# A change to a kernel

A Trainium2 kernel in Tile. Each change is traced through the code before it is run; then its result is given, and at the end why.

## The inputs

From the reference program:

~~~python
D_MODEL = 1024
BATCH = 1
SEQ = 1024
DEPTH = 1
PLE_DIM = 256
NORM_EPS = 1e-6
S5_WIDTH = 512
S5_GROUP = 16
S5_GROUPS = S5_WIDTH // S5_GROUP
S5_STATE = 64
S5_DT_MIN = 1e-3
S5_DT_MAX = 1e-1
LRU_WIDTH = 1280
LRU_HEADS = 10
LRU_HEAD_DIM = LRU_WIDTH // LRU_HEADS
LRU_C = 8.0
CONV_WIDTH = 4
IN_SPLITS = (
    S5_WIDTH,
    2 * S5_WIDTH,
    2 * S5_WIDTH + LRU_WIDTH,
    2 * S5_WIDTH + 2 * LRU_WIDTH,
    2 * S5_WIDTH + 2 * LRU_WIDTH + D_MODEL,
)
IN_COLS = 2 * S5_WIDTH + 2 * LRU_WIDTH + 2 * D_MODEL
kernel_name = 'hybrid_s5_rglru_gated_parallel'
~~~

The reference program's inputs, by name, type and shape:

~~~text
x: float32 [1, 1024, 1024]
p: float32 [1, 1, 1024, 256]
g_pre: float32 [1, 1024]
w_in: float32 [1, 1024, 5632]
s5_a_re: float32 [1, 32, 64]
s5_a_im: float32 [1, 32, 64]
s5_log_dt: float32 [1, 32]
s5_b_re: float32 [1, 32, 64, 16]
s5_b_im: float32 [1, 32, 64, 16]
s5_c_re: float32 [1, 32, 16, 64]
s5_c_im: float32 [1, 32, 16, 64]
s5_d: float32 [1, 512]
w_glu: float32 [1, 512, 1024]
w_bs: float32 [1, 512, 1024]
conv_w: float32 [1, 4, 1280]
conv_b: float32 [1, 1280]
lru_w_a: float32 [1, 10, 128, 128]
lru_b_a: float32 [1, 1280]
lru_w_x: float32 [1, 10, 128, 128]
lru_b_x: float32 [1, 1280]
lru_lambda: float32 [1, 1280]
w_bl: float32 [1, 1280, 1024]
w_out: float32 [1, 1024, 1024]
g_post: float32 [1, 1024]
w_ple: float32 [1, 256, 1024]
w_ple_gate: float32 [1, 1024, 1024]
~~~

## The kernel

This version passes the check below. Parts that the changes do not touch are left out, as marked.

~~~python
import math
from contextlib import ExitStack
import concourse.bass as bass
import concourse.tile as tile
from concourse import mybir
from concourse._compat import with_exitstack
from concourse.masks import make_identity
F32 = mybir.dt.float32
F32R = mybir.dt.float32r
I32 = mybir.dt.int32
AF = mybir.ActivationFunctionType
ALU = mybir.AluOpType
PSUM = bass.MemoryType.PSUM
DRAM = bass.MemoryType.DRAM
P = 128
NT = 1024
HT = 512
ND = 8
NS = 4
NL = 10
EPS = 1e-6
MAGIC = 12582912.0
# ... lines 23 to 25 left out
TWO_PI = (6.28125, 0.0019340515136718750, 1.2552365660667419e-06, -4.6957524e-10)
CPAR = (("g_pre", 8), ("g_post", 8), ("lam", 10), ("b_a", 10), ("b_x", 10), ("conv_b", 10), ("conv_w", 40))
SPAR = (("a_re", 16), ("a_im", 16), ("log_dt", 16), ("d_skip", 32),
        ("b_re", 256), ("b_im", 256), ("c_re", 256), ("c_im", 256))
PARTS = ("A11", "S2", "A12", "S3", "S1", "A22", "S4")
PARTS_EARLY_12 = ("A11", "S2", "A12", "S1", "S3", "S4", "A22")
def weight_plan():
# ... lines 33 to 37 left out
    def cut(c):
        for o in range(0, c[1], 4):
            quads.append(("plain", c, o, min(4, c[1] - o)))
    def col(name, m, ks):
        return [(name, k, m) for k in ks]
    def plain(names):
        for o in range(0, len(names), 8):
            cut(chunk(names[o:o + 8]))
    def pairs(name, rows, nk, gates=None, parts=PARTS):
        h = nk // 2
        lo, hi = range(h), range(h, nk)
        c0 = chunk([b for ks in (lo, hi) for r in rows for b in col(name, r[0], ks)])
        c1 = chunk([b for ks in (lo, hi) for r in rows for b in col(name, r[1], ks)])
        for n, part in enumerate(parts):
            quads.append((part, c0, c1, 4))
            if n == 0 and gates is not None:
# ... lines 54 to 61 stand in the diff
        pairs("w_in", [(8 + m, 18 + m)], ND, m - 1 if m else None, PARTS_EARLY_12)
    pairs("w_in", [(6, 7)], ND, NL - 1)
    for d in range(ND):
        if d == 3:
            for js in ((0, 2), (1, 3)):
                pairs("w_glu", [(4 + j, j) for j in js], NS)
        if d == 0:
            for ks in (range(0, 4), range(4, 8), range(8, 10)):
                plain(col("w_bl", 0, ks) + col("w_bl", 1, ks))
        elif d > 1:
            for ks in (range(0, 8), range(8, 10)):
                plain(col("w_bl", d, ks))
    for d in range(0, ND, 4):
        pairs("w_bs", [(d, d + 1), (d + 2, d + 3)], NS)
    lo, hi = range(4), range(4, 8)
    for cs in ([chunk(col("w_out", m, ks) + col("w_out", m + 1, ks))
                for g in (0, 4) for ks in (lo, hi) for m in (g, g + 2)],
               [chunk(col("w_ple_gate", m, range(ND))) for m in range(ND)]):
        for _ in range(2):
            for c in cs:
# ... lines 82 to 84 left out
class Weights:
    RING = 6
    RAW = 4
    def __init__(self, ctx, tc, src):
        self.nc = tc.nc
        self.src = src
        self.rawp = ctx.enter_context(tc.tile_pool(name="wraw", bufs=self.RAW))
        self.tmp = ctx.enter_context(tc.tile_pool(name="wtmp", bufs=1))
        self.ring = ctx.enter_context(tc.tile_pool(name="wring", bufs=self.RING))
        self.raws = {}
        self.live = [[], []]
# ... lines 96 to 100 left out
        self.pos = 0
    def load(self, c):
        if c[1] == 2:
            t = self.tmp.tile([P, 2 * P], F32, tag="rawg", name=f"wraw{self.loads}")
        else:
            t = self.rawp.tile([P, 8 * P], F32, tag="raw", name=f"wraw{self.loads}")
# ... lines 107 to 109 left out
    def fetch(self, upto):
        while self.fetched <= min(upto, len(QUADS) - 1):
            q = QUADS[self.fetched]
            need = 2 if q[0] == "A11" else 1 if q[0] == "plain" and q[2] == 0 else 0
            small = need == 1 and q[1][1] == 2
            live = self.live[small] = [i for i in self.live[small] if i >= len(self.done)]
            if need + len(live) > (1 if small else self.RAW):
                return
            if need:
                last = self.fetched + (6 if need == 2 else 1 if q[1][1] > 4 else 0)
                last += need == 2 and self.fetched + 1 < len(QUADS) and QUADS[self.fetched + 1][0] == "plain"
                live += [last] * need
                self.raws[self.fetched] = [self.load(c) for c in q[1:1 + need]]
            elif q[0] == "plain":
                self.raws[self.fetched] = self.raws[self.fetched - 1]
            self.fetched += 1
    def sum(self, upto):
        G = self.nc.gpsimd
        while len(self.ready) <= min(upto, len(QUADS) - 1):
            i = len(self.ready)
            self.fetch(i)
            q = QUADS[i]
            s = self.sums
            def add(name, a, b, op, into=None):
                if into is None:
                    s[name] = self.tmp.tile([P, HT], F32, tag=name, name=f"w{name}_{i}")
                else:
                    s[name] = s[into]
                G.tensor_tensor(s[name], s[a], s[b], op)
            if q[0] == "plain":
                _, c, o, n = q
                self.ready.append((self.raws[i][0][:, o * P:(o + n) * P], n))
                continue
            if q[0] == "A11":
                r0, r1 = self.raws[i]
                s.update(A11=r0[:, :HT], A12=r0[:, HT:], A21=r1[:, :HT], A22=r1[:, HT:])
            elif q[0] == "S2":
                add("S1", "A21", "A22", ALU.add)
                add("S2", "S1", "A11", ALU.subtract)
            elif q[0] == "S3":
                add("S3", "A11", "A21", ALU.subtract, "A21")
            elif q[0] == "S4":
                add("S4", "A12", "S2", ALU.subtract, "S2")
            self.ready.append((s[q[0]], 4))
    def make(self, upto):
        nc = self.nc
        while len(self.done) <= min(upto, len(QUADS) - 1):
            i = len(self.done)
            self.sum(i)
            src, n = self.ready[i]
            t = self.ring.tile([P, 2, 4, P], F32R, tag="q", name=f"wq{i}")
            hi = t[:, 0].rearrange("p b m -> p (b m)")[:, :n * P]
            lo = t[:, 1].rearrange("p b m -> p (b m)")[:, :n * P]
            nc.scalar.activation(hi, src, AF.Copy)
            nc.gpsimd.tensor_tensor(lo, src, hi.bitcast(F32), ALU.subtract)
            self.done.append(t)
    def next(self):
        self.make(self.pos)
        t = self.done[self.pos]
        n = QUADS[self.pos][3]
        self.pos += 1
        return [(t[:, 0, b, :], t[:, 1, b, :]) for b in range(n)]
    def ahead(self):
        n = self.pos + self.RING - 2
        self.make(n)
        self.fetch(n + 8)
        self.sum(n + 2)
@with_exitstack
def tile_hybrid_trunk(
    ctx: ExitStack,
    tc: tile.TileContext,
    x: bass.AP,
    p: bass.AP,
    w: bass.AP,
    cpar: bass.AP,
    spar: bass.AP,
    out: bass.AP,
):
    nc = tc.nc
    V, S, G, T = nc.vector, nc.scalar, nc.gpsimd, nc.tensor
    const = ctx.enter_context(tc.tile_pool(name="const", bufs=1))
    dram = ctx.enter_context(tc.tile_pool(name="dram", bufs=1, space=DRAM))
    pp = ctx.enter_context(tc.tile_pool(name="pp", bufs=6, space=PSUM))
    px = ctx.enter_context(tc.tile_pool(name="px", bufs=2, space=PSUM))
    W = Weights(ctx, tc, w)
    pages = ctx.enter_context(tc.tile_pool(name="pages", bufs=1))
    page_pool = {i: pages for i in range(14)}
    def page(i, name, dt=F32R):
        return page_pool[i].tile([P, 2 * NT], dt, tag=f"pg{i}", name=name)
    ple_d = dram.tile([ND, P, NT], F32, name="ple_d")
    sgl_d = dram.tile([ND, P, NT], F32, name="sgl_d")
    sgs_d = dram.tile([ND, P, NT], F32, name="sgs_d")
    sil_d = dram.tile([NS, P, NT], F32, name="sil_d")
    ms_d = dram.tile([ND, P, NT], F32, name="ms_d")
    yl_d = dram.tile([NL, P, NT], F32, name="yl_d")
    u_d = dram.tile([NS, 8, 16, 8, P], F32, name="u_d")
    y_d = dram.tile([NS, 8, 16, 8, P], F32, name="y_d")
# ... lines 207 to 212 left out
    ident = cst([P, P], "ident")
    make_identity(nc, ident)
    halfpi = cst([P, 1], "halfpi", math.pi / 2)
    cp_t = cst([P, sum(n for _, n in CPAR)], "cp_t")
    sp8 = cst([P, NL], "sp8")
    nsp8 = cst([P, NL], "nsp8")
    cp = {}
    o = 0
    for nm, n in CPAR:
        cp[nm] = cp_t[:, o:o + n]
        o += n
    gpre, gpost, conv_w, conv_b, b_a, b_x = (
        cp[n] for n in ("g_pre", "g_post", "conv_w", "conv_b", "b_a", "b_x"))
    HALF = [slice(0, HT), slice(HT, NT)]
    def split(hi, lo, src, eng=None):
        S.activation(hi, src, AF.Copy)
        (eng or V).tensor_tensor(lo, src, hi.bitcast(F32), ALU.subtract)
    def three(ps, wb, xb, start, stop, more=False):
        (wh, wl), (xh, xl) = wb, xb
        T.matmul(ps, wh, xh, start=start, stop=False, skip_group_check=more)
        T.matmul(ps, wh, xl, start=False, stop=False, skip_group_check=more)
        T.matmul(ps, wl, xh, start=False, stop=stop, skip_group_check=more)
    def bank(name):
        return pp.tile([P, HT], F32, tag="pp", name=name)
    bg = []
    def tick():
        for g in list(bg):
            if next(g, bg) is bg:
                bg.remove(g)
    def drain():
        while bg:
            tick()
    def plain(nk, rhs, name, halves=(0, 1), wblocks=None):
        ps = {h: bank(f"ps_{name}_{h}") for h in halves}
        k = 0
        while k < nk:
            if wblocks is None:
                W.ahead()
            for wb in (wblocks or W.next()):
                for h in halves:
                    three(ps[h], wb, rhs(k, h), k == 0, k == nk - 1)
                k += 1
# ... lines 255 to 270 stand in the diff
                tick()
        return ps
    def strassen(ops, kh, npr, pool, name, dest, done, early_12=False, post=lambda: None):
        rng = range(npr)
        def run(op, banks, start):
            W.ahead()
            q = W.next()
            for i in rng:
                for k in range(kh):
                    three(banks[i], q[i * kh + k], ops[op](k), start and k == 0, k == kh - 1, not start)
            tick()
        def banks(n):
            return [bank(f"{name}{n}{i}") for i in rng]
        xs = banks("X")
        run("B11", xs, True)
        u2 = pool if isinstance(pool, list) else [
            pool.tile([P, HT], F32, tag=f"u2{i}", name=f"{name}u2{i}", bufs=2 if npr == 1 else 1) for i in rng]
        for i in rng:
            S.activation(u2[i], xs[i], AF.Copy)
        post()
        ys = banks("Y")
        run("T2", ys, True)
# ... lines 293 to 295 left out
        run("B21", xs, False)
        for i in rng:
            done(i, "11", xs[i])
        post()
        mid = [("T3", banks("Z"), "21", "T4"), ("T1", banks("W"), "12", "B22")]
# ... lines 301 to 303 left out
        for n, (op, bs, _, _) in enumerate(mid):
# ... lines 305 to 310 left out
        for n, (_, bs, which, op) in enumerate(mid):
# ... lines 312 to 318 left out
    def build_ops(q, ops, lo_eng):
        q11, q12, q21, q22 = q
        split(*ops["B11"], q11, lo_eng())
        split(*ops["B22"], q22, lo_eng())
        yield
        V.tensor_tensor(q11, q12, q11, ALU.subtract)
        V.tensor_tensor(q12, q22, q12, ALU.subtract)
        V.tensor_tensor(q22, q22, q11, ALU.subtract)
        split(*ops["T2"], q22, lo_eng())
        yield
        split(*ops["B21"], q21, lo_eng())
        V.tensor_tensor(q21, q21, q22, ALU.subtract)
        split(*ops["T3"], q12, lo_eng())
        yield
        split(*ops["T1"], q11, lo_eng())
        split(*ops["T4"], q21, lo_eng())
        yield
    def tok_rstd(pool, ssq, n, name, res, diag=None):
        nch = n // P
        ps = px.tile([P, HT], F32, tag="px", name=f"pst_{name}")
        for c in range(nch):
            T.matmul(ps[:, c:c + 1], ssq[:, c * P:(c + 1) * P], ones[:, 0:1], start=True, stop=True)
        yield
        v = pool.tile([P, 4, ND], F32, tag="rs", name=f"rs_{name}")
        var, r, t, sd = (v[:, i, :nch] for i in range(4))
        V.tensor_scalar(var, ps[:, :nch], 1.0 / (ND * P), EPS, ALU.mult, ALU.add)
        S.activation(sd, var, AF.Sqrt)
        V.reciprocal(r, sd)
        V.tensor_tensor(t, r, r, ALU.mult)
        V.tensor_tensor(t, t, var, ALU.mult)
        V.tensor_scalar(t, t, -0.5, 1.5, ALU.mult, ALU.add)
        V.tensor_tensor(r, r, t, ALU.mult)
        if diag is None:
            diag = pool.tile([P, nch * P], F32, tag="diag", name=f"diag_{name}")
        diag = diag.rearrange("p (c t) -> p c t", c=nch)
        for h in range(n // HT):
# ... lines 355 to 368 stand in the diff
        V.tensor_scalar(kf, x0, LOG2E, MAGIC, ALU.mult, ALU.add)
        V.tensor_scalar(kf, kf, MAGIC, None, ALU.subtract)
        V.scalar_tensor_tensor(x0, kf, -LN2_HI, x0, ALU.mult, ALU.add)
# ... lines 372 to 380 stand in the diff
        V.tensor_scalar(q, sc, 0.5, None, ALU.subtract)
        V.tensor_tensor(m1, m1, q, ALU.add)
        V.tensor_scalar(m1, m1, 2.0, None, ALU.mult)
        return e, m1
    def quarter(t):
        return t.rearrange("p (k n) -> p k n", n=HT)
    tc.swap_default_side()
    s5x = ExitStack()
    sk = s5x.enter_context(tc.tile_pool(name="sk", bufs=1))
# ... lines 390 to 419 stand in the diff
    r8 = sk.tile([P, 16], F32, name="r8")
    sinp = sk.tile([P, 128], F32, name="sinp")
# ... lines 422 to 593 stand in the diff
    wk = s5x.enter_context(tc.tile_pool(name="wk", bufs=1))
    c_re, c_im, c_nim = (g16(cc[:, i]) for i in range(3))
    cosv = cosp.rearrange("p (m i) -> p m i", m=8)
    sinv = sinp.rearrange("p (m i) -> p m i", m=8)
    s5 = {}
    def s5_table(hb):
        i0 = 2 * hb
        tt = wk.tile([P, 2, 2, P], F32, tag="tt", name=f"tt{hb}", bufs=2)
        s5["tt", hb] = tt
        sa = wk.tile([P, 2, 2, 64], F32, tag="sa", name=f"sa{hb}")
        sb = wk.tile([P, 2, 2, 64], F32, tag="sb", name=f"sb{hb}")
        V.memset(tt[:, 0, :, 0:1], 1.0)
        V.memset(tt[:, 1, :, 0:1], 0.0)
        for m in range(7):
            n = 1 << m
            er = cosv[:, m + 1, i0:i0 + 2].unsqueeze(1).unsqueeze(3).to_broadcast([P, 2, 2, n])
            ei = sinv[:, m + 1, i0:i0 + 2].unsqueeze(1).unsqueeze(3).to_broadcast([P, 2, 2, n])
            src = tt[:, :, :, 0:n]
            V.tensor_tensor(sa[:, :, :, :n], src, er, ALU.mult)
            V.tensor_tensor(sb[:, :, :, :n], src, ei, ALU.mult)
            V.tensor_tensor(tt[:, 0, :, n:2 * n], sa[:, 0, :, :n], sb[:, 1, :, :n], ALU.subtract)
            V.tensor_tensor(tt[:, 1, :, n:2 * n], sa[:, 1, :, :n], sb[:, 0, :, :n], ALU.add)
            if m >= 3:
                yield
    def powers(t, hb, sl):
        return t[:, sl, 2 * hb:2 * hb + 2].rearrange("p d i -> p i d").unsqueeze(3)
    def s5_out_weights(hb):
        i0 = 2 * hb
        ca_r, ca_i = (wk.tile([P, 2, 9, 16], F32, tag=f"ca_{n}", name=f"ca_{n}{hb}", bufs=2) for n in "ri")
        s5["ca", hb] = (ca_r, ca_i)
        t9 = wk.tile([P, 4, P], F32, tag="kt", name=f"t9_{hb}").rearrange("p g m -> p (g m)")[:, :288]
        t9 = t9.rearrange("p (i d c) -> p i d c", i=2, d=9)
        pr, pi = (powers(t, hb, slice(0, 9)).to_broadcast([P, 2, 9, 16]) for t in (pw_r, pw_i))
        cr, ci, cn = (t[:, i0:i0 + 2, :].unsqueeze(2).to_broadcast([P, 2, 9, 16]) for t in (c_re, c_im, c_nim))
        G.tensor_tensor(ca_r, pr, cr, ALU.mult)
        G.tensor_tensor(t9, pi, ci, ALU.mult)
        G.tensor_tensor(ca_r, ca_r, t9, ALU.subtract)
        G.tensor_tensor(ca_i, pr, cn, ALU.mult)
        G.tensor_tensor(t9, pi, cr, ALU.mult)
        G.tensor_tensor(ca_i, ca_i, t9, ALU.subtract)
    def s5_main(hb, table):
        b, i0, g0 = hb // 2, 2 * hb, 4 * (hb % 2)
# ... lines 636 to 645 left out
        br, bi = (t[:, i0:i0 + 2, :].unsqueeze(2).to_broadcast([P, 2, 8, 16]) for t in (bb_r, bb_i))
# ... lines 647 to 656 left out
        ps = px.tile([P, HT], F32, tag="px", name=f"pwin{hb}")
# ... lines 658 to 665 left out
        for g2 in range(2):
            ps = px.tile([P, HT], F32, tag="px", name=f"pkt{hb}_{g2}")
# ... lines 668 to 685 left out
        yield
        q = wk.tile([P, 2, 2, P], F32, tag="q", name=f"q{hb}")
        cosb = tt[:, 0].unsqueeze(1).to_broadcast([P, 2, 2, P])
        sinb = tt[:, 1].unsqueeze(1).to_broadcast([P, 2, 2, P])
# ... lines 690 to 692 left out
        V.tensor_tensor(q[:, 1], ta[:, 1], tb[:, 0], ALU.subtract)
        if hb < 7:
            s5_out_weights(hb + 1)
        yield
        qf = q.rearrange("p r i k -> p (r i k)")
        V.tensor_tensor_scan(qf, dec.rearrange("p r i k -> p (r i k)"), qf, 0.0, ALU.mult, ALU.add)
        next(table, None)
# ... lines 700 to 703 left out
        V.tensor_tensor(q[:, 0, :, 1:], ta[:, 0, :, :e], tb[:, 1, :, :e], ALU.subtract)
        V.tensor_tensor(q[:, 1, :, 1:], ta[:, 1, :, :e], tb[:, 0, :, :e], ALU.add)
        yield
        next(table, None)
        ysb = wk.tile([P, 4, P], F32, tag="kt", name=f"ysb{hb}")
        for g2 in range(2):
            ps = px.tile([P, HT], F32, tag="px", name=f"py{hb}_{g2}")
            rows = slice(64 * g2, 64 * g2 + 64)
            for i in range(2):
                gl = 2 * i + g2
                o_ = ps[:, i * P:(i + 1) * P]
                T.matmul(o_, toep[:, gl, :], U[:, gl, :], start=True, stop=False)
                for r, ct_ in enumerate((ca_r, ca_i)):
                    T.matmul(o_, ct_[rows, i, 1:9, :].rearrange("p d c -> p (d c)"), q[rows, r, i, :],
                             start=False, stop=r == 1)
            S.activation(ysb[:, g2::2, :], ps[:, :2 * P].rearrange("p (g k) -> p g k", g=2), AF.Gelu_apprx_tanh)
        for j in range(8):
            nc.sync.dma_start(y_d[b][g0:g0 + 4, :, j, :].rearrange("g c k -> c g k"), ysb[16 * j:16 * j + 16])
# ... lines 722 to 735 stand in the diff
        def dest(i, which):
            return tmp(f"c{which}_{wm}")
        def done(i, which, c):
            row, h = m + int(which[0]) - 1, int(which[1]) - 1
            t = c
            if which == "11" or silu:
                t = tmp(f"sg{which}_{wm}")
            S.activation(t, c, AF.Sigmoid)
            if silu:
                V.tensor_tensor(t, t, c, ALU.mult)
            nc.sync.dma_start(dst[row][:, HALF[h]], t)
        strassen(hop, 4, 1, pool, f"L{wm}", dest, done)
    bg.append(s5_all())
    for m in range(0, ND, 2):
        light(36 + m, m, sgl_d, False, ev, ev_tile)
    for m in range(0, ND, 2):
        light(28 + m, m, sgs_d, False, ev, ev_tile)
    light(4, 0, sil_d, True, ev, ev_tile)
    drain()
    s5x.close()
    lctx = ExitStack()
    l1 = lctx.enter_context(tc.tile_pool(name="l1", bufs=1))
    def lru_pair(m):
        xp = l1.tile([P, NT + 3], F32, tag="xp", name=f"xp{m}")
        c = l1.tile([P, NT], F32, tag="c", name=f"c{m}", bufs=2)
        g = l1.tile([P, NT], F32, tag="g", name=f"g{m}", bufs=2)
        V.memset(xp[:, 0:3], 0.0)
        w_ = [conv_w[:, 4 * m + j:4 * m + j + 1] for j in range(4)]
        def taps(h, js):
            cs = c[:, HALF[h]]
            for j in js:
                xs = xp[:, h * HT + j:h * HT + j + HT]
                if j == 3:
                    V.tensor_scalar(cs, xs, w_[3], conv_b[:, m:m + 1], ALU.mult, ALU.add)
# ... lines 770 to 782 left out
    def lru_rest(m, taps, c, g):
# ... lines 784 to 793 left out
        wb = W.next()
        def gates(h):
            for t, b, bias in ((r, wb[0], b_a), (i, wb[1], b_x)):
                ps = px.tile([P, HT], F32, tag="px", name=f"pg{m}{h}")
# ... lines 798 to 803 left out
        sq = l1.tile([P, NT], F32, tag="sq", name=f"sq{m}")
# ... lines 805 to 807 left out
        S.activation(ta, r, AF.Tanh, scale=sp8[:, m:m + 1])
# ... lines 809 to 811 left out
        S.activation(r, r, AF.Exp, scale=nsp8[:, m:m + 1])
# ... lines 813 to 819 left out
        for _ in range(3 if m < NL - 1 else 1):
# ... lines 821 to 847 left out
        (G if m in (2,) else V).tensor_tensor(yl[m][:, 1], t[:, 1], t[:, 0], ALU.subtract)
# ... lines 849 to 871 left out
        for _ in gen:
# ... lines 873 to 891 left out
    def bl(ds):
# ... lines 893 to 897 left out
        ps = two(NL, ylr, "bl") if len(ds) > 1 else [plain(NL, ylr, f"bl{ds[0]}")]
# ... lines 899 to 905 left out
    drain()
# ... lines 907 to 939 left out
    drain()
# ... lines 941 to 948 left out
    slot = [0, 0]
    todo, late, mls = [], [], []
    def prefetch():
        while len(mls) < min(len(todo), 3):
            _, _, row, h = todo[len(mls)]
# ... lines 954 to 958 left out
        for _ in range(min(n, len(todo))):
# ... lines 960 to 993 left out
    def load_x():
        for i in (11, 12, 13, 14):
            x1p.append(page(i, f"x1{i}", F32).rearrange("p (k n) -> p k n", k=2))
        for k in range(ND):
            nc.sync.dma_start(x1p[k // 2][:, k % 2], x[k * P:(k + 1) * P, :])
# ... lines 999 to 1001 left out
    def out_half(h):
        mix = [quarter(page(15 + 2 * h + q, f"mix{h}{q}", F32)) for q in range(2)]
        ssq = sqp[:, h, :]
        bs = {}
        for n in range(2 * ND):
# ... lines 1007 to 1016 left out
            ps = bs[m]
# ... lines 1018 to 1020 left out
            else:
                sq = sqp[:, 2 + m % 2, :]
# ... lines 1023 to 1026 left out
    def post_half(h, mix, ssq):
        out_ = []
        yield from tok_rstd(po, ssq, HT, f"post{h}", out_)
        rb = out_[0]
# ... lines 1031 to 1037 left out
    def gate_half(h, hl):
        for m in range(ND):
            pl = plp[:, m % 4, :]
            nc.sync.dma_start(pl, ple_d[m][:, HALF[h]])
            ps = plain(ND, lambda k, _: (hl(0, k), hl(1, k)), f"pg{h}{m}", (h,))[h]
            sb = sbp[:, m % 4, :]
# ... lines 1044 to 1048 left out
    drain()
# ... lines 1050 to 1053 left out
    drain()
    bg.append(post_half(1, *m1))
    gate_half(0, x1hl[0])
    drain()
    gate_half(1, x1hl[1])
def kernel(**inputs):
# ... lines 1060 to 1066 left out
    for nm, k, m in BLOCKS:
        if nm in ("w_a", "w_x"):
# ... lines 1069 to 1075 left out
    v = {
# ... lines 1077 to 1086 left out
        "d_skip": np.tile(a["s5_d"][0].reshape(32, 16).T, (8, 1)),
# ... lines 1088 to 1101 left out
    aps = [
        nc.dram_tensor(n, t.shape, mybir.dt.from_np(t.dtype), kind="ExternalInput").ap()
        for n, t in arrays.items()
    ]
    aps.append(nc.dram_tensor("out_t", (NT, NT), F32, kind="ExternalOutput").ap())
# ... lines 1107 to 1110 left out
~~~

## The check

Each version is built for the chip and then run in the instruction-level simulator with its race detector on. The run must end, and the outputs must be finite and agree with the reference within bounds. A version can fail by a data race, a semaphore race, a deadlock, NaN or inf, wrong values, a read of memory that it has not written, or a refusal by the build. The simulator fills memory that was never written with NaN and refuses most reads of bytes that still belong to an earlier tile. Tile gives a tile its slot at its first write; tiles of one tag take their slots in the order in which the code first writes them, while other ready work may be reordered; a deadlock over slots is found when the kernel is built.

## Change 1, to the kernel above

~~~diff
--- before.py
+++ after.py
@@ -54,8 +54,9 @@
                 plain([("w_a", gates, 0), ("w_x", gates, 0)])
     for m in range(0, ND, 2):
         plain(col("w_ple", m, range(2)) + col("w_ple", m + 1, range(2)))
-    for m in range(NS):
-        plain(col("w_in", m, range(ND)))
+    for m in range(0, NS, 2):
+        for ks in (range(4), range(4, ND)):
+            plain(col("w_in", m, ks) + col("w_in", m + 1, ks))
     for m in (36, 38, 40, 42, 28, 30, 32, 34, 4):
         pairs("w_in", [(m, m + 1)], ND)
     for m in range(NL):
@@ -255,16 +256,17 @@
             if wblocks is None:
                 tick()
         return ps
-    def two(nk, rhs, name):
+    def two(nk, rhs, name, pre=lambda k: None):
         ps = [[bank(f"ps_{name}{t}_{h}") for h in range(2)] for t in range(2)]
         for k0 in range(0, nk, 4):
-            W.ahead()
             wb = W.next()
             if k0 + 4 <= nk:
-                W.ahead()
                 wb += W.next()
             n = len(wb) // 2
             for k in range(k0, k0 + n):
+                pre(k)
+                if k % 2 == 0:
+                    W.ahead()
                 for t in range(2):
                     for h in range(2):
                         three(ps[t][h], wb[t * n + k - k0], rhs(k, h), k == 0, k == nk - 1)
@@ -355,14 +357,14 @@
             pb = px.tile([P, HT], F32, tag="px", name=f"psb_{name}_{h}")
             for c in range(4):
                 cc = 4 * h + c
-                V.tensor_scalar(diag[:, cc, :], ident, r[:, cc:cc + 1], None, ALU.mult)
+                (G if h else V).tensor_scalar(diag[:, cc, :], ident, r[:, cc:cc + 1], None, ALU.mult)
             yield
             for c in range(4):
                 cc = 4 * h + c
                 T.matmul(pb[:, c * P:(c + 1) * P], ones, diag[:, cc, :], start=True, stop=True)
             res.append(pb)
         yield
-    def pexp(take, src, n, name):
+    def pexp(take, src, n):
         x0, kf, q, e, m1 = (take(n) for _ in range(5))
         si = take(n).bitcast(I32)
         V.tensor_scalar(x0, src, -87.3, 89.0, ALU.max, ALU.min)
@@ -372,9 +374,11 @@
         V.scalar_tensor_tensor(x0, kf, -LN2_LO, x0, ALU.mult, ALU.add)
         V.tensor_scalar(si, kf, 126.0, 8388608.0, ALU.add, ALU.mult)
         sc = si.bitcast(F32)
+        yield
         V.tensor_scalar(q, x0, 1.0 / math.factorial(9), None, ALU.mult)
         for d in range(8, 0, -1):
             V.scalar_tensor_tensor(q, q, 1.0 / math.factorial(d), x0, ALU.add, ALU.mult)
+        yield
         V.scalar_tensor_tensor(e, q, 1.0, sc, ALU.add, ALU.mult)
         V.tensor_scalar(e, e, 2.0, None, ALU.mult)
         V.tensor_tensor(m1, q, sc, ALU.mult)
@@ -390,30 +394,18 @@
     pctx = ExitStack()
     pro = pctx.enter_context(tc.tile_pool(name="pro", bufs=1))
     xt = pro.tile([P, ND, NT], F32, name="xt")
-    sdp = page(9, "sdp", F32)
-    ssq = sdp[:, :NT]
-    pf = page(2, "pf", F32).rearrange("p (k n) -> p k n", k=2)
-    p_hi = page(3, "p_hi").rearrange("p (k n) -> p k n", k=2)
-    p_lo = page(6, "p_lo").rearrange("p (k n) -> p k n", k=2)
-    sqs = page(7, "sqs", F32).rearrange("p (k n) -> p k n", k=2)
-    nc.sync.dma_start(pf[:, 0, :], p[0:P, :])
-    nc.sync.dma_start(pf[:, 1, :], p[P:2 * P, :])
-    W.make(0)
-    nc.sync.dma_start(cp_t, cpar)
-    for k in range(2):
-        nc.sync.dma_start(xt[:, k, :], x[k * P:(k + 1) * P, :])
-    W.make(2)
-    for k in range(2, ND):
-        nc.sync.dma_start(xt[:, k, :], x[k * P:(k + 1) * P, :])
-    for k in range(2):
-        split(p_hi[:, k, :], p_lo[:, k, :], pf[:, k, :])
-    S.activation(ssq, xt[:, 0, :], AF.Square)
-    for k in range(1, ND):
-        sq = sqs[:, k % 2, :]
-        S.activation(sq, xt[:, k, :], AF.Square)
-        V.tensor_tensor(ssq, ssq, sq, ALU.add)
-    for k in range(ND):
-        V.tensor_scalar(xt[:, k, :], xt[:, k, :], gpre[:, k:k + 1], None, ALU.mult)
+    def two_rows(i, name, dt=F32):
+        return page(i, name, dt).rearrange("p (k n) -> p k n", k=2)
+    sdp = two_rows(9, "sdp")
+    ssq = sdp[:, 0]
+    pf, p_hi, p_lo = two_rows(12, "pf"), two_rows(3, "p_hi", F32R), two_rows(6, "p_lo", F32R)
+    sqs = two_rows(7, "sqs")
+    ple_sb = [two_rows(i, f"ple_sb{i}") for i in (4, 5, 13, 8)]
+    scratch = page(2, "scratch", F32)
+    NPAR = sum(n for _, n in SPAR)
+    pt = scratch[:, :NPAR - 512]
+    ET = mybir.EngineType
+    ctx.enter_context(tc.manual_schedule(engines={ET.PE, ET.DVE, ET.Activation, ET.Pool}))
     cc = sk.tile([P, 3, 256], F32, name="cc")
     bb = sk.tile([P, 2, 256], F32, name="bb")
     dd = sk.tile([16, 32, 16], F32, name="dd")
@@ -422,172 +414,242 @@
     cosp = sk.tile([P, 128], F32, name="cosp")
     pw = sk.tile([P, 2, 9, 16], F32, name="pw")
     toep = sk.tile([P, 4, P], F32, name="toep")
+    tq64 = sk.tile([P, 84], F32, name="tq64")
     G.memset(toep, 0.0)
-    sps = [page(4 + j, f"sp{j}", F32) for j in range(2)]
-    spo = [0, 0]
-    def take(n):
-        j = 0 if spo[0] + n <= 2 * NT else 1
-        spo[j] += n
-        assert spo[j] <= 2 * NT
-        return sps[j][:, spo[j] - n:spo[j]]
-    pt = take(sum(n for _, n in SPAR))
-    nc.sync.dma_start(pt, spar)
-    pv = {}
-    o = 0
-    for nm, n in SPAR:
-        pv[nm] = pt[:, o:o + n]
-        o += n
-    def small(n, name):
-        return take(n)
-    ex_in = small(26, "ex_in")
-    V.tensor_copy(ex_in[:, 0:16], pv["log_dt"])
-    V.scalar_tensor_tensor(ex_in[:, 16:26], cp["lam"], -1.0, cp["lam"], ALU.mult, ALU.min)
-    ex1, _ = pexp(take, ex_in, 26, "a")
-    dt = ex1[:, 0:16]
-    el = ex1[:, 16:26]
-    z, z2, lg = small(10, "z"), small(10, "z2"), small(10, "lg")
-    V.tensor_scalar(z, el, 2.0, None, ALU.add)
-    V.reciprocal(z, z)
-    V.tensor_tensor(z, z, el, ALU.mult)
-    V.tensor_tensor(z2, z, z, ALU.mult)
-    V.tensor_scalar(lg, z2, 1.0 / 19.0, None, ALU.mult)
-    for n in (17, 15, 13, 11, 9, 7, 5, 3):
-        V.scalar_tensor_tensor(lg, lg, 1.0 / n, z2, ALU.add, ALU.mult)
-    V.scalar_tensor_tensor(lg, lg, 1.0, z, ALU.add, ALU.mult)
-    V.tensor_scalar(z2, cp["lam"], -1.0, 0.0, ALU.mult, ALU.max)
-    V.scalar_tensor_tensor(lg, lg, 2.0, z2, ALU.mult, ALU.add)
-    V.tensor_scalar(sp8, lg, 8.0, None, ALU.mult)
-    V.tensor_scalar(nsp8, lg, -8.0, None, ALU.mult)
-    mg_in = small(32, "mg_in")
-    V.tensor_tensor(mg_in[:, 0:16], pv["a_re"], dt, ALU.mult)
-    V.tensor_scalar(mg_in[:, 16:32], mg_in[:, 0:16], 8.0, None, ALU.mult)
-    ex2, em2 = pexp(take, mg_in, 32, "b")
-    mag, em1 = ex2[:, 0:16], em2[:, 0:16]
-    V.tensor_copy(r8, ex2[:, 16:32])
-    ph = small(128, "ph")
-    V.tensor_tensor(ph[:, 0:16], pv["a_im"], dt, ALU.mult)
-    for m in range(7):
-        V.tensor_scalar(ph[:, 16 * (m + 1):16 * (m + 2)], ph[:, 0:16], 8.0 * 2 ** m, None, ALU.mult)
-    kq, sn, cs, cosm = (small(128, n) for n in ("kq", "sn", "cs", "cosm"))
-    V.tensor_scalar(kq, ph, 1.0 / (2.0 * math.pi), MAGIC, ALU.mult, ALU.add)
-    V.tensor_scalar(kq, kq, MAGIC, None, ALU.subtract)
-    for c in TWO_PI:
-        V.scalar_tensor_tensor(ph, kq, -c, ph, ALU.mult, ALU.add)
-    V.tensor_scalar(ph, ph, 3.1415925, -3.1415925, ALU.min, ALU.max)
-    S.activation(sn, ph, AF.Sin, scale=0.5)
-    S.activation(cs, ph, AF.Sin, scale=-0.5, bias=halfpi)
-    V.scalar_tensor_tensor(sinp, sn, 2.0, cs, ALU.mult, ALU.mult)
-    V.scalar_tensor_tensor(cosm, sn, -2.0, sn, ALU.mult, ALU.mult)
-    V.tensor_scalar(cosp, cosm, 1.0, None, ALU.add)
-    pw_r, pw_i = pw[:, 0], pw[:, 1]
-    tq = take(64).rearrange("p (d i) -> p d i", d=4)
-    V.memset(pw_r[:, 0, :], 1.0)
-    V.memset(pw_i[:, 0, :], 0.0)
-    V.tensor_tensor(pw_r[:, 1, :], mag, cosp[:, 0:16], ALU.mult)
-    V.tensor_tensor(pw_i[:, 1, :], mag, sinp[:, 0:16], ALU.mult)
-    for n in (1, 2, 4):
-        br = pw_r[:, n:n + 1, :].to_broadcast([P, n, 16])
-        bi = pw_i[:, n:n + 1, :].to_broadcast([P, n, 16])
-        ar, ai = pw_r[:, 1:1 + n, :], pw_i[:, 1:1 + n, :]
-        dr, di = pw_r[:, 1 + n:1 + 2 * n, :], pw_i[:, 1 + n:1 + 2 * n, :]
-        t = tq[:, :n, :]
-        V.tensor_tensor(t, ai, bi, ALU.mult)
-        V.tensor_tensor(dr, ar, br, ALU.mult)
-        V.tensor_tensor(dr, dr, t, ALU.subtract)
-        V.tensor_tensor(t, ai, br, ALU.mult)
-        V.tensor_tensor(di, ar, bi, ALU.mult)
-        V.tensor_tensor(di, di, t, ALU.add)
-    nr, den, zr, zi, tz = (small(16, n) for n in ("nr", "den", "zr", "zi", "tz"))
-    lr, li = pv["a_re"], pv["a_im"]
-    ni = pw_i[:, 1, :]
-    V.tensor_tensor(nr, mag, cosm[:, 0:16], ALU.mult)
-    V.tensor_tensor(nr, nr, em1, ALU.add)
-    V.tensor_tensor(den, lr, lr, ALU.mult)
-    V.tensor_tensor(tz, li, li, ALU.mult)
-    V.tensor_tensor(den, den, tz, ALU.add)
-    V.reciprocal(den, den)
-    V.tensor_tensor(zr, nr, lr, ALU.mult)
-    V.tensor_tensor(tz, ni, li, ALU.mult)
-    V.tensor_tensor(zr, zr, tz, ALU.add)
-    V.tensor_tensor(zr, zr, den, ALU.mult)
-    V.tensor_tensor(zi, ni, lr, ALU.mult)
-    V.tensor_tensor(tz, nr, li, ALU.mult)
-    V.tensor_tensor(zi, zi, tz, ALU.subtract)
-    V.tensor_tensor(zi, zi, den, ALU.mult)
+    def load_x(ks):
+        for k in ks:
+            nc.sync.dma_start(xt[:, k, :], x[k * P:(k + 1) * P, :])
+    W.fetch(0)
+    for k in range(2):
+        for h in range(2):
+            nc.sync.dma_start(pf[:, k, HALF[h]], p[k * P:(k + 1) * P, HALF[h]])
+    nc.sync.dma_start(cp_t, cpar)
+    nc.sync.dma_start(pt, spar[:, :NPAR - 512])
+    W.fetch(1)
+    load_x(range(0, 3))
+    W.fetch(2)
+    load_x(range(3, 6))
+    W.fetch(3)
+    load_x(range(6, 8))
+    W.fetch(7)
+    nc.sync.dma_start(cc[:, :2], spar[:, NPAR - 512:].rearrange("p (r n) -> p r n", r=2))
+    W.make(0)
+    for k in range(2):
+        for h in range(2):
+            split(p_hi[:, k, HALF[h]], p_lo[:, k, HALF[h]], pf[:, k, HALF[h]])
+    W.make(1)
     def g16(t):
         return t.rearrange("p (i c) -> p i c", i=16)
-    bt = g16(take(256))
-    zrb = zr.unsqueeze(2).to_broadcast([P, 16, 16])
-    zib = zi.unsqueeze(2).to_broadcast([P, 16, 16])
+    pw_r, pw_i = pw[:, 0], pw[:, 1]
     bb_r, bb_i = g16(bb[:, 0]), g16(bb[:, 1])
-    V.tensor_tensor(bb_r, g16(pv["b_re"]), zrb, ALU.mult)
-    V.tensor_tensor(bt, g16(pv["b_im"]), zib, ALU.mult)
-    V.tensor_tensor(bb_r, bb_r, bt, ALU.subtract)
-    V.tensor_tensor(bb_i, g16(pv["b_im"]), zrb, ALU.mult)
-    V.tensor_tensor(bt, g16(pv["b_re"]), zib, ALU.mult)
-    V.tensor_tensor(bb_i, bb_i, bt, ALU.add)
-    V.tensor_copy(cc[:, 0], pv["c_re"])
-    V.tensor_copy(cc[:, 1], pv["c_im"])
-    V.tensor_scalar(cc[:, 2], pv["c_im"], -1.0, None, ALU.mult)
-    V.tensor_tensor(
-        dd, ident[:16, :16].unsqueeze(1).to_broadcast([16, 32, 16]),
-        pv["d_skip"][:16].unsqueeze(2).to_broadcast([16, 32, 16]), ALU.mult)
-    ple_sb = page(8, "ple_sb", F32).rearrange("p (k n) -> p k n", n=HT)
-    n = 0
-    for m in range(0, ND, 2):
-        wb = W.next()
-        W.ahead()
-        for q in range(2):
-            ps = plain(2, lambda k, h: (p_hi[:, k, HALF[h]], p_lo[:, k, HALF[h]]), f"ple{m + q}",
-                       wblocks=wb[2 * q:2 * q + 2])
+    def s5_params():
+        used = [NPAR - 512]
+        def take(n):
+            used[0] += n
+            assert used[0] <= 2 * NT
+            return scratch[:, used[0] - n:used[0]]
+        pv = {}
+        o = 0
+        for nm, n in SPAR[:-2]:
+            pv[nm] = pt[:, o:o + n]
+            o += n
+        ex_in = take(26)
+        V.tensor_copy(ex_in[:, 0:16], pv["log_dt"])
+        V.scalar_tensor_tensor(ex_in[:, 16:26], cp["lam"], -1.0, cp["lam"], ALU.mult, ALU.min)
+        ex1, _ = yield from pexp(take, ex_in, 26)
+        dt = ex1[:, 0:16]
+        el = ex1[:, 16:26]
+        yield
+        z, z2, lg = take(10), take(10), take(10)
+        V.tensor_scalar(z, el, 2.0, None, ALU.add)
+        V.reciprocal(z, z)
+        V.tensor_tensor(z, z, el, ALU.mult)
+        V.tensor_tensor(z2, z, z, ALU.mult)
+        V.tensor_scalar(lg, z2, 1.0 / 19.0, None, ALU.mult)
+        for n in (17, 15, 13, 11, 9, 7, 5, 3):
+            V.scalar_tensor_tensor(lg, lg, 1.0 / n, z2, ALU.add, ALU.mult)
+        yield
+        V.scalar_tensor_tensor(lg, lg, 1.0, z, ALU.add, ALU.mult)
+        V.tensor_scalar(z2, cp["lam"], -1.0, 0.0, ALU.mult, ALU.max)
+        V.scalar_tensor_tensor(lg, lg, 2.0, z2, ALU.mult, ALU.add)
+        V.tensor_scalar(sp8, lg, 8.0, None, ALU.mult)
+        V.tensor_scalar(nsp8, lg, -8.0, None, ALU.mult)
+        yield
+        mg_in = take(32)
+        V.tensor_tensor(mg_in[:, 0:16], pv["a_re"], dt, ALU.mult)
+        V.tensor_scalar(mg_in[:, 16:32], mg_in[:, 0:16], 8.0, None, ALU.mult)
+        ex2, em2 = yield from pexp(take, mg_in, 32)
+        mag, em1 = ex2[:, 0:16], em2[:, 0:16]
+        V.tensor_copy(r8, ex2[:, 16:32])
+        yield
+        ph = take(128)
+        V.tensor_tensor(ph[:, 0:16], pv["a_im"], dt, ALU.mult)
+        for m in range(7):
+            V.tensor_scalar(ph[:, 16 * (m + 1):16 * (m + 2)], ph[:, 0:16], 8.0 * 2 ** m, None, ALU.mult)
+        yield
+        kq, sn, cs, cosm = (take(128) for _ in range(4))
+        V.tensor_scalar(kq, ph, 1.0 / (2.0 * math.pi), MAGIC, ALU.mult, ALU.add)
+        V.tensor_scalar(kq, kq, MAGIC, None, ALU.subtract)
+        for c in TWO_PI:
+            V.scalar_tensor_tensor(ph, kq, -c, ph, ALU.mult, ALU.add)
+        V.tensor_scalar(ph, ph, 3.1415925, -3.1415925, ALU.min, ALU.max)
+        S.activation(sn, ph, AF.Sin, scale=0.5)
+        S.activation(cs, ph, AF.Sin, scale=-0.5, bias=halfpi)
+        yield
+        V.scalar_tensor_tensor(sinp, sn, 2.0, cs, ALU.mult, ALU.mult)
+        V.scalar_tensor_tensor(cosm, sn, -2.0, sn, ALU.mult, ALU.mult)
+        V.tensor_scalar(cosp, cosm, 1.0, None, ALU.add)
+        yield
+        tq = tq64[:, :64].rearrange("p (d i) -> p d i", d=4)
+        V.memset(pw_r[:, 0, :], 1.0)
+        V.memset(pw_i[:, 0, :], 0.0)
+        V.tensor_tensor(pw_r[:, 1, :], mag, cosp[:, 0:16], ALU.mult)
+        V.tensor_tensor(pw_i[:, 1, :], mag, sinp[:, 0:16], ALU.mult)
+        for n in (1, 2, 4):
+            yield
+            br = pw_r[:, n:n + 1, :].to_broadcast([P, n, 16])
+            bi = pw_i[:, n:n + 1, :].to_broadcast([P, n, 16])
+            ar, ai = pw_r[:, 1:1 + n, :], pw_i[:, 1:1 + n, :]
+            dr, di = pw_r[:, 1 + n:1 + 2 * n, :], pw_i[:, 1 + n:1 + 2 * n, :]
+            t = tq[:, :n, :]
+            V.tensor_tensor(t, ai, bi, ALU.mult)
+            V.tensor_tensor(dr, ar, br, ALU.mult)
+            V.tensor_tensor(dr, dr, t, ALU.subtract)
+            V.tensor_tensor(t, ai, br, ALU.mult)
+            V.tensor_tensor(di, ar, bi, ALU.mult)
+            V.tensor_tensor(di, di, t, ALU.add)
+        yield
+        nr, den, zr, zi, tz = (take(16) for _ in range(5))
+        lr, li = pv["a_re"], pv["a_im"]
+        ni = pw_i[:, 1, :]
+        V.tensor_tensor(nr, mag, cosm[:, 0:16], ALU.mult)
+        V.tensor_tensor(nr, nr, em1, ALU.add)
+        V.tensor_tensor(den, lr, lr, ALU.mult)
+        V.tensor_tensor(tz, li, li, ALU.mult)
+        V.tensor_tensor(den, den, tz, ALU.add)
+        V.reciprocal(den, den)
+        yield
+        V.tensor_tensor(zr, nr, lr, ALU.mult)
+        V.tensor_tensor(tz, ni, li, ALU.mult)
+        V.tensor_tensor(zr, zr, tz, ALU.add)
+        V.tensor_tensor(zr, zr, den, ALU.mult)
+        yield
+        V.tensor_tensor(zi, ni, lr, ALU.mult)
+        V.tensor_tensor(tz, nr, li, ALU.mult)
+        V.tensor_tensor(zi, zi, tz, ALU.subtract)
+        V.tensor_tensor(zi, zi, den, ALU.mult)
+        bt = g16(take(256))
+        zrb = zr.unsqueeze(2).to_broadcast([P, 16, 16])
+        zib = zi.unsqueeze(2).to_broadcast([P, 16, 16])
+        yield
+        V.tensor_tensor(bb_r, g16(pv["b_re"]), zrb, ALU.mult)
+        V.tensor_tensor(bt, g16(pv["b_im"]), zib, ALU.mult)
+        V.tensor_tensor(bb_r, bb_r, bt, ALU.subtract)
+        yield
+        V.tensor_tensor(bb_i, g16(pv["b_im"]), zrb, ALU.mult)
+        V.tensor_tensor(bt, g16(pv["b_re"]), zib, ALU.mult)
+        V.tensor_tensor(bb_i, bb_i, bt, ALU.add)
+        yield
+        V.tensor_scalar(cc[:, 2], cc[:, 1], -1.0, None, ALU.mult)
+        V.tensor_tensor(
+            dd, ident[:16, :16].unsqueeze(1).to_broadcast([16, 32, 16]),
+            pv["d_skip"][:16].unsqueeze(2).to_broadcast([16, 32, 16]), ALU.mult)
+    prep = s5_params()
+    def prep_steps(n):
+        for _ in range(n):
+            next(prep, None)
+    prep_steps(3)
+    def square(k):
+        S.activation(sqs[:, k % 2] if k else ssq, xt[:, k, :], AF.Square)
+        if k == ND - 1:
             for h in range(2):
-                sb = ple_sb[:, n % 4, :]
-                if n % 2:
-                    V.tensor_copy(sb, ps[h])
-                else:
-                    S.activation(sb, ps[h], AF.Copy)
-                nc.sync.dma_start(ple_d[m + q][:, HALF[h]], sb)
-                n += 1
+                V.tensor_tensor(ssq[:, HALF[h]], ssq[:, HALF[h]], sqs[:, k % 2, HALF[h]], ALU.add)
+        elif k:
+            V.tensor_tensor(ssq, ssq, sqs[:, k % 2], ALU.add)
+        if 0 < k < ND - 1:
+            prep_steps(1)
+    def ple(m, wb):
+        ps = plain(2, lambda k, h: (p_hi[:, k, HALF[h]], p_lo[:, k, HALF[h]]), f"ple{m}", wblocks=wb)
+        sb = ple_sb[m // 2][:, m % 2]
+        for h in range(2):
+            S.activation(sb[:, HALF[h]], ps[h], AF.Copy)
+        nc.sync.dma_start(ple_d[m], sb)
+    rb = []
+    stats = tok_rstd(pro, ssq, NT, "pre", rb, sdp[:, 1])
+    after = {0: (0,), 1: (1, 2), 2: (3,), 3: (4, 5), 4: (6,), 5: (7,)}
+    for m in range(ND):
+        if m % 2 == 0:
+            wb = W.next()
+        if m == ND - 1:
+            next(stats)
+        ple(m, wb[2 * (m % 2):2 * (m % 2) + 2])
+        for k in after.get(m, ()):
+            square(k)
+        if m in (1, 4):
+            W.make(2 + m // 4)
+        if m == ND - 2:
+            W.make(5)
+    for _ in stats:
+        pass
     hq = {n: [quarter(page(i0 + j, f"h{n}{j}")) for j in range(2)]
           for n, i0 in (("B11", 0), ("B21", 4), ("B12", 10), ("B22", 12))}
-    rb = []
-    for _ in tok_rstd(pro, ssq, NT, "pre", rb, sdp[:, NT:]):
-        pass
-    for k in range(ND):
-        for h in range(2):
-            V.tensor_tensor(xt[:, k, HALF[h]], xt[:, k, HALF[h]], rb[h], ALU.mult)
-            hi, lo = hq[f"B{1 + k // 4}{1 + h}"]
-            split(hi[:, k % 4, :], lo[:, k % 4, :], xt[:, k, HALF[h]], G if (2 * k + h) % 3 == 2 else V)
     def hplain(k, h):
         hi, lo = hq[f"B{1 + k // 4}{1 + h}"]
         return hi[:, k % 4, :], lo[:, k % 4, :]
-    for m in range(NS):
-        ps = plain(ND, hplain, f"u{m}")
+    def h_hi(k):
         for h in range(2):
-            up = pro.tile([P, 8, 64], F32, tag=f"up{h}", name=f"up{h}_{m}")
-            S.activation(up.rearrange("p j k -> p k j"), ps[h].rearrange("p (k j) -> p k j", j=8), AF.Copy)
-            nc.sync.dma_start(
-                u_d[m].rearrange("g c j k -> (g c) j k")[:, :, 64 * h:64 * h + 64], up)
-    hops = {}
-    for n, i0 in (("T2", 2), ("T3", 6), ("T1", 8)):
-        hops[n] = [quarter(page(i0 + j, f"h{n}{j}")) for j in range(2)]
-    cnt = [0]
-    def alt():
-        cnt[0] += 1
-        return G if cnt[0] % 3 == 0 else V
-    for k in range(4):
-        q11, q12, q21, q22 = (xt[:, 4 * (a // 2) + k, HALF[a % 2]] for a in range(4))
-        V.tensor_tensor(q11, q12, q11, ALU.subtract)
-        V.tensor_tensor(q12, q22, q12, ALU.subtract)
-        V.tensor_tensor(q22, q22, q11, ALU.subtract)
-        V.tensor_tensor(q21, q21, q22, ALU.subtract)
-        for n, q in (("T2", q22), ("T3", q12), ("T1", q11)):
-            split(hops[n][0][:, k, :], hops[n][1][:, k, :], q, alt())
-    hops["T4"] = [quarter(page(10 + j, f"hT4{j}")) for j in range(2)]
-    for k in range(4):
-        split(hops["T4"][0][:, k, :], hops["T4"][1][:, k, :], xt[:, 4 + k, HALF[0]], alt())
-    for n in ("B11", "B21", "B22"):
-        hops[n] = hq[n]
+            xs = xt[:, k, HALF[h]]
+            V.scalar_tensor_tensor(xs, xs, gpre[:, k:k + 1], rb[h], ALU.mult, ALU.mult)
+            S.activation(hplain(k, h)[0], xs, AF.Copy)
+    def h_build(k):
+        if k == 0:
+            h_hi(0)
+        if k + 1 < ND:
+            h_hi(k + 1)
+        for h in range(2):
+            hi, lo = hplain(k, h)
+            (G if h else V).tensor_tensor(lo, xt[:, k, HALF[h]], hi.bitcast(F32), ALU.subtract)
+    def u_pair(m, pre):
+        ps = two(ND, hplain, f"u{m}", pre)
+        for t in range(2):
+            for h in range(2):
+                up = pro.tile([P, 8, 64], F32, tag=f"up{h}", name=f"up{h}_{m + t}")
+                S.activation(up.rearrange("p j k -> p k j"), ps[t][h].rearrange("p (k j) -> p k j", j=8), AF.Copy)
+                nc.sync.dma_start(
+                    u_d[m + t].rearrange("g c j k -> (g c) j k")[:, :, 64 * h:64 * h + 64], up)
+    u_pair(0, h_build)
+    def t_build():
+        yield
+        for n, i0 in (("T2", 2), ("T3", 6), ("T1", 8)):
+            hops[n] = [quarter(page(i0 + j, f"h{n}{j}")) for j in range(2)]
+        for k in range(4):
+            E = G if k == 3 else V
+            q11, q12, q21, q22 = (xt[:, 4 * (a // 2) + k, HALF[a % 2]] for a in range(4))
+            E.tensor_tensor(q11, q12, q11, ALU.subtract)
+            E.tensor_tensor(q12, q22, q12, ALU.subtract)
+            E.tensor_tensor(q22, q22, q11, ALU.subtract)
+        yield
+        for n, a in (("T2", 3), ("T3", 1), ("T1", 0)):
+            for k in range(4):
+                split(hops[n][0][:, k, :], hops[n][1][:, k, :], xt[:, 4 * (a // 2) + k, HALF[a % 2]],
+                      G if k % 2 else V)
+                if k % 2:
+                    yield
+        hops["T4"] = [quarter(page(10 + j, f"hT4{j}")) for j in range(2)]
+        for k in range(4):
+            q = xt[:, 4 + k, HALF[0]]
+            V.tensor_tensor(q, q, xt[:, 4 + k, HALF[1]], ALU.subtract)
+            split(hops["T4"][0][:, k, :], hops["T4"][1][:, k, :], q, G if k % 2 else V)
+    hops = {n: hq[n] for n in ("B11", "B21", "B22")}
+    def t_after_prep():
+        for _ in prep:
+            next(prep, None)
+            next(prep, None)
+            yield
+        yield from t_build()
+    bg.append(t_after_prep())
+    u_pair(2, lambda k: None)
+    drain()
     hop = {n: (lambda k, t=t: (t[0][:, k, :], t[1][:, k, :])) for n, t in hops.items()}
     pctx.close()
     ev = s5x.enter_context(tc.tile_pool(name="ev", bufs=2))
@@ -722,14 +784,12 @@
         for _ in table:
             pass
     def s5_all():
+        yield from s5_table(0)
+        s5_out_weights(0)
+        yield
         for hb in range(8):
             table = s5_table(hb + 1) if hb < 7 else iter(())
             yield from s5_main(hb, table)
-    for _ in s5_table(0):
-        pass
-    s5_out_weights(0)
-    ET = mybir.EngineType
-    ctx.enter_context(tc.manual_schedule(engines={ET.PE, ET.DVE, ET.Activation, ET.Pool}))
     def ev_tile(name):
         return ev.tile([P, HT], F32, tag="c", name=name, bufs=4)
     def light(wm, m, dst, silu, pool, tmp):
~~~

### Trace

1. The hunks, in the diff's order.
   - `weight_plan`: `w_in` columns 0..3 become column pairs, cut in K halves; this changes quad order for ring tag "q" and raw tag "raw".
   - `two`: gains `pre`; `W.ahead()` moves from before each `W.next()` to after both, on even k.
   - `tok_rstd`: the diag build for half 1 moves to Pool.
   - `pexp`: becomes a generator with two yields and loses its `name` argument.
   - Prologue: pages 12, 3, 6, 7, 9, 2 and 4/5/13/8 are reassigned; `manual_schedule` for PE, DVE, Activation and Pool moves here; tile `tq64` is added.
   - Parameters become generator `s5_params` on page 2; `cc[:, :2]` is loaded by DMA; squares, `ple` and `stats` interleave.
   - h is built by `h_build` as the `pre` of `u_pair(0, ...)`; the T operands by `t_build` in `bg` during `u_pair(2, ...)`.
   - The first S5 table moves into `s5_all`.

2. Weight indices. The `w_ple` calls give four quads, 0..3. For m=0, `col("w_in", 0, range(4)) + col("w_in", 1, range(4))` is 8 blocks, cut at o=0 and o=4: quads 4 (column 0, k 0..3) and 5 (column 1, k 0..3). Quads 6 and 7 hold k 4..7; quads 8..11 serve columns 2 and 3. In `two`, n = 8 // 2 = 4 and `wb[t * n + k - k0]` gives column t, block k - k0. For k0=4, t=1, k=7 the index is 7, the last block. The index is right. The body of `chunk` is left out.

3. Raw slots before the first `two`. `W.fetch(0)` to `W.fetch(3)` load quads 0..3 and fill live to 4, RAW being 4. `W.fetch(7)` meets quad 4 with 1 + 4 > 4 and returns. `W.make(5)` after ple(6) finds `len(self.done)` = 4 when it reaches quad 4, so the old entries are filtered out and the load is issued. Raw slots pose no problem here.

4. Scratch space and parameters. NPAR = 48 + 32 + 1024 = 1104, so `pt` holds 592 columns, and `SPAR[:-2]` also sums to 80 + 512 = 592. The takes are 26 + 156 + 30 + 32 + 192 + 128 + 512 + 80 + 256 = 1412; with 592 that is 2004, within 2048. `tq64[:, :64]` lies inside its 84 columns. `cc[:, :2]` receives c_re and c_im, the last 512 columns, before `cc[:, 2]` reads `cc[:, 1]`.

5. Is ssq complete before the stats matmuls? `after` puts `square(7)` behind ple(5), and `next(stats)` comes at m=7. Yes. The two "px" banks in `rb` come after `pst_pre`, whose only reader, the `var` instruction, is emitted before either. The diag work given to `G` reads `ident` and `r` in SBUF; the Trainium skill's PSUM page bars GpSimd from PSUM, and no operand here is there.

6. Could T4 overwrite B12 (pages 10, 11) too early? `s5_params` has 20 yields. `prep_steps(3)` and six squares take 9 steps. In `t_after_prep` each trip takes three, so four ticks finish it; tick 5 stops at the first yield of `t_build`, tick 6 does the subtractions, ticks 7 and 8 split T2. `u_pair(2, ...)` ticks eight times if the printed `tick()` is in the k loop, as its indentation says. T4 is first written in `drain()`, after B12's last read at k=3. T2 takes page 2 after `prep` has ended.

7. Ring slots in the prologue. `RING = 6`, and `self.ring` has `bufs=self.RING`. `make` runs to 0, 1, 2, 3, then 5. Tiles wq0..wq5 fill all six slots, and `pos` is 4 after the fourth `W.next()`. wq0..wq3 have their last readers emitted by the end of ple(7).

8. Ring slots in `u_pair(0, h_build)`. At k0=0 `wb = W.next()` returns wq4 and `wb += W.next()` returns wq5; `pos` is 6. At k=0, `pre(0)` emits `h_hi(0)`, `h_hi(1)` and the lo parts of k=0. Then `W.ahead()` computes `n = self.pos + self.RING - 2` = 10 and calls `make(10)`. The loop `while len(self.done) <= 10` writes wq6, wq7, wq8, wq9 and wq10. wq6..wq9 take the slots of wq0..wq3. wq10 needs the slot of wq4.
   Is wq4 finished by then? Its four blocks are read by `three(ps[0][h], wb[k], ...)` for k = 0..3, and none of those matmuls has been emitted yet. Seven tiles, wq4..wq10, are wanted at once in six slots.

9. How did the former order keep to six? With position p, the first `ahead` makes p..p+4; after one `next` the second makes up to p+5: tiles p..p+5, six. The new call has p+2 as its position and reaches p+6. The excess of one is real.

10. Is this only a wait, or a cycle? A wait on wq4 would resolve if the remaining matmuls had their operands. The engines are now held to program order by `manual_schedule`, entered above this code.
   - Activation: `nc.scalar.activation(hi, src, AF.Copy)` for wq10 waits for wq4's release. Behind it stands `h_hi(2)`, emitted by `pre(1)`.
   - PE: the k=2 matmuls on wq4 read `hplain(2, h)[0]`, which only that `h_hi(2)` writes.
   - wq4 is released only after its reads at k=2 and k=3.
   So Activation waits for PE and PE waits for a later Activation instruction. Pool closes a second loop sooner: the wq10 lo subtract reads `hi`, so Pool stops there, and the half 1 lo part for k=1, `(G if h else V)`, stands behind it while the k=1 matmuls need it.

11. Could the fetch limits keep `make` from reaching 10? At quad 6 `done` has 6 entries; quad 4's raw entry expires at 5 and is dropped. Quad 8 likewise drops quad 6's entry, which expires at 7, and quad 10 drops quad 8's. Nothing returns early. `QUADS` goes well beyond 10, so the `min` does not cap it.

12. The same excess in `u_pair(2, ...)` has rhs tiles complete already, so its wq4 counterpart could drain there; the cycle belongs to the call with `h_build`. Callers of `alt` in left-out lines cannot be checked; `small` and `take` are likewise gone from function scope.

13. Weighing. Parameter space, page lifetimes, stats order and weight indices hold. The one fault found does not depend on timing: wq10's first write waits for wq4, whose readers need h pieces queued behind that write on Activation and Pool. Slots are settled while the kernel is built, so the cycle should be met there, before any value is computed. The forecast is a deadlock over the weight ring.

Verdict before the run: it deadlocks (chance of passing: 5 in 100).

### Result

The version deadlocked.

~~~text
DeadlockException: Deadlock detected!
Tile wraw33_3318 (needed by I-3319, InstDMACopy from kernel.py::109) is waiting for a slot of tag 'rawg' of pool 'wtmp' (bufs=1); all of that tag's slots are held by wraw30_3147.
Tile wq10_478 (needed by I-479, InstActivation from kernel.py::164) is waiting for a slot of tag 'q' of pool 'wring' (bufs=6); all of that tag's slots are held by wq4_380, wq5_383, wq6_462, wq7_465, wq8_470, wq9_473.
Tile wraw11_565 (needed by I-566, InstDMACopy from kernel.py::109) is waiting for a slot of tag 'raw' of pool 'wraw' (bufs=4); all of that tag's slots are held by wraw10_563, wraw7_476, wraw8_481, wraw9_483.
If the tiles on a line above must be live at the same time, raise bufs= for their tag or give some of them another tag.
  line 1167, in kernel: with tile.TileContext(nc) as tc:
~~~

## Trying a fix

Steps 8 and 10 found it: wq10 wants a seventh slot of tag 'q' while wq4 to wq9 hold six. Lines wraw33 and wraw11 likely follow from it. The moved `W.ahead()` must count two unfinished quads; limiting only `two` spares other callers and also covers `bl`.

~~~diff
--- before.py
+++ after.py
@@ -171,6 +171,6 @@
         self.pos += 1
         return [(t[:, 0, b, :], t[:, 1, b, :]) for b in range(n)]
-    def ahead(self):
-        n = self.pos + self.RING - 2
+    def ahead(self, held=1):
+        n = self.pos + self.RING - 1 - held
         self.make(n)
         self.fetch(n + 8)
@@ -267,5 +267,5 @@
                 pre(k)
                 if k % 2 == 0:
-                    W.ahead()
+                    W.ahead(2)
                 for t in range(2):
                     for h in range(2):
~~~

With `pos` 6 the call now stops at wq9, so wq4 to wq9 fill six slots. At k0=4, wq10 and wq11 take slots whose matmuls are already emitted. Other callers keep their reach. The raw fetch and the sums run one quad later than in the failing version, which adds no live tile. The remaining risk is a second fault in the new prologue or in left-out code that this deadlock hid. Chance of passing: 85 in 100.

The patched version passed the check.

The run confirms that the deadlock is gone; it passed in the simulator, not on a chip. The patch cures the fault for the check: every tile made ahead now has a slot. It gives up one tile of reach in the failing version's prefetch. Where `two` takes a single quad, as at k0=8 with `NL` rows, `W.ahead(2)` counts one more than is held, leaving a ring slot unused. Both hunks ran together only.

## Why change 1 failed

The deciding rule is one slot per live tile of a tag; it stands in the code as `bufs=self.RING`. The bound in `ahead` leaves room for one tile already handed out by `next()` and still unread. Before the change, `two` called `W.ahead()` before each `W.next()`, so from position p it reached only p..p+5, six tiles. The wait became a cycle because `manual_schedule` keeps Activation and Pool in code order.

On a chip. The build stops while the instructions are being ordered, so no program exists and nothing reaches a chip.

The trace in hindsight. The cause found is the real one. Steps 8 and 10 decided it: the count of seven tiles on six slots, then the turn from a wait into a cycle through program order. One line of step 1 is false, without bearing on the forecast: it lists pages 3, 6, 7 and 9 as reassigned, but `p_hi`, `p_lo`, `sqs` and `sdp` keep those pages; `pf` moves from 2 to 12, the parameter scratch from 4 and 5 to 2, and `ple_sb` from 8 to 4, 5, 13 and 8. Step 12's view that the excess in `u_pair(2, ...)` could drain by itself is not run, since `W.ahead(2)` alters that call too; its remark on `alt` rests on left-out lines. The patched version keeps the page reuse, stats order and scratch layout of steps 4 to 6, so those doubts close for the check.

To carry over. When a prefetch call moves past the calls that hand out ring tiles, count handed-out but unread tiles plus tiles made ahead against `bufs`. If the count exceeds it, check whether the readers of the oldest tile need work that must come after the new tile's first write; under a manual schedule that includes all later work on the engine that makes that write, if it is held to code order, and on any other engine held to code order behind an instruction that waits for that write.
